# A change to a kernel

A Trainium2 kernel in Tile. Each change is traced through the code before it is run; then its result is given, and at the end why.

## The inputs

From the reference program:

~~~python
D_MODEL = 1024
BATCH = 1
SEQ = 1024
DEPTH = 1
DEC_BATCH = 1
DEC_SEQ = 64
PAST_LEN = 512
CHUNK = 64
Q_BLOCK = 128
GLA_HEADS = 4
GLA_DK = D_MODEL // 2 // GLA_HEADS
GLA_DV = D_MODEL // GLA_HEADS
GLA_QK = GLA_HEADS * GLA_DK
GLA_V = GLA_HEADS * GLA_DV
GLA_GATE_RANK = 16
GLA_GATE_TEMP = 16.0
SB_HEADS = 8
SB_DH = D_MODEL // SB_HEADS
SB_W = SB_HEADS * SB_DH
D_FF = 2816
LN_EPS = 1e-5
DN_ALPHA = (2 * DEPTH) ** 0.25
DN_BETA = (8 * DEPTH) ** -0.25
SPLITS = (GLA_QK, GLA_QK, GLA_V, GLA_V, GLA_GATE_RANK, SB_W, SB_W, SB_W, D_MODEL, D_MODEL)
D_IN = sum(SPLITS)
SPLIT_POINTS = tuple(int(v) for v in np.cumsum(SPLITS)[:-1])
kernel_name = 'gla_stickbreaking_macaron_deepnorm_stream'
_drawn_inputs = setup_inputs
def setup_inputs(seed: int = 0) -> dict:
    key = jax.random.key(seed)
    ks = iter(jax.random.split(key, 32))
    def nrm(shape, scale):
        return jax.random.normal(next(ks), shape, jnp.float32) * scale
    L = DEPTH
    return {
        'x_prompt': nrm((BATCH, SEQ, D_MODEL), 1.0),
        'x_sample': nrm((DEC_BATCH, DEC_SEQ, D_MODEL), 1.0),
        'state_gla': nrm((L, DEC_BATCH, GLA_HEADS, GLA_DK, GLA_DV), 1.0),
        'cache_sb_k': nrm((L, DEC_BATCH, PAST_LEN, SB_HEADS, SB_DH), 1.0),
        'cache_sb_v': nrm((L, DEC_BATCH, PAST_LEN, SB_HEADS, SB_DH), 1.0),
        'ffn1_w_in': nrm((L, D_MODEL, 2 * D_FF), D_MODEL ** -0.5),
        'ffn1_w_out': nrm((L, D_FF, D_MODEL), D_FF ** -0.5 * DN_BETA),
        'ln1_g': 1.0 + nrm((L, D_MODEL), 0.02),
        'ln1_b': nrm((L, D_MODEL), 0.02),
        'w_in': nrm((L, D_MODEL, D_IN), D_MODEL ** -0.5),
        'w_gla_gate_up': nrm((L, GLA_GATE_RANK, GLA_QK), GLA_GATE_RANK ** -0.5),
        'b_gla_gate': nrm((L, GLA_QK), 0.1),
        'g_gla_norm': 1.0 + nrm((L, GLA_HEADS, GLA_DV), 0.02),
        'w_gla_o': nrm((L, GLA_V, D_MODEL), GLA_V ** -0.5),
        'w_sb_o': nrm((L, SB_W, D_MODEL), SB_W ** -0.5),
        'w_out': nrm((L, D_MODEL, D_MODEL), D_MODEL ** -0.5 * DN_BETA),
        'ln2_g': 1.0 + nrm((L, D_MODEL), 0.02),
        'ln2_b': nrm((L, D_MODEL), 0.02),
        'ffn2_w_in': nrm((L, D_MODEL, 2 * D_FF), D_MODEL ** -0.5),
        'ffn2_w_out': nrm((L, D_FF, D_MODEL), D_FF ** -0.5 * DN_BETA),
        'ln3_g': 1.0 + nrm((L, D_MODEL), 0.02),
        'ln3_b': nrm((L, D_MODEL), 0.02),
    }
def setup_inputs(seed=0):
    import zlib
    import numpy as np
    out = dict(_drawn_inputs(seed))
    spreads = {}
    factors = {'cache_sb_k': 98.4,
     'g_gla_norm': 70.292,
     'ln2_g': 2.814,
     'ln2_b': 2.841,
     'ln3_g': 25.734,
     'ln3_b': 23.91,
     'cache_sb_v': 6.162}
    for name, (base, spread) in spreads.items():
        noise = np.random.default_rng([zlib.crc32(name.encode()), seed]).standard_normal(out[name].shape)
        drawn = base * np.exp(spread * noise) if base else spread * noise
        out[name] = __import__('jax').numpy.asarray(drawn.astype(out[name].dtype))
    for name, factor in factors.items():
        out[name] = (out[name] * factor).astype(out[name].dtype)
    return out
~~~

## The kernel

This version passes the check below. Parts that the changes do not touch are left out, as marked.

~~~python
from contextlib import ExitStack
from itertools import chain
import numpy as np
import concourse.bacc as bacc
import concourse.bass as bass
import concourse.tile as tile
from concourse import mybir
from concourse._compat import with_exitstack
from concourse.bass_utils import run_bass_kernel_spmd
from concourse.masks import make_identity
F32 = mybir.dt.float32
F32R = mybir.dt.float32r
U8 = mybir.dt.uint8
AF = mybir.ActivationFunctionType
ALU = mybir.AluOpType
PSUM = bass.MemoryType.PSUM
DRAM = bass.MemoryType.DRAM
P = 128
D = 1024
KT = D // P
TP = 1024
TS = 64
T = TP + TS
PAST = 512
DFF = 2816
NH = DFF // P
ALPHA = 2.0 ** 0.25
# ... lines 28 to 33 stand in the diff
SBH = 8
C_GQ, C_GK, C_GV, C_GR, C_LR = 0, 512, 1024, 2048, 3072
C_SQ, C_SK, C_SV, C_GA, C_GB = 3088, 4112, 5136, 6160, 7184
QSCALE = 128.0 ** -0.5
INV_TEMP = 1.0 / 16.0
V_LN1G, V_LN1B, V_LN2G, V_LN2B, V_LN3G, V_LN3B, V_BG, V_GN = 0, 8, 16, 24, 32, 40, 48, 52
NV = 60
def f32(ap):
    return ap.bitcast(F32)
def weave(main, filler):
    due = 0.0
    for want in main:
        due += want
        while due > 0:
            got = next(filler, None)
            if got is None:
                due = 0.0
                break
            due -= got
def drain(gen, us=None):
    for got in gen:
        if us is not None:
            us -= got
            if us <= 0:
                return
def alternate(*gens):
    gens = list(gens)
    while gens:
        for g in list(gens):
            want = next(g, None)
            if want is None:
                gens.remove(g)
            else:
                yield want
def cost(n, w):
    return n * w / 2400.0
@with_exitstack
def tile_encoder_layer(
    ctx: ExitStack,
    tc: tile.TileContext,
    x, state, cache_k, cache_v, vecs, lnrows,
    f1_in, f1_out, w_in, w_up, w_ao, w_bo, w_o, f2_in, f2_out,
    y_out, k_out, v_out, gla_p, gla_s,
# ... lines 77 to 96 stand in the diff
    nc.gpsimd.memset(ones, 1.0 / D)
# ... lines 98 to 119 stand in the diff
        nc.sync.dma_start(out=wup[:16, :], in_=w_up)
        nc.sync.dma_start(out=wup[16:, :], in_=w_up)
        wlr = wp.tile([P, 1024], F32, name="raw", tag="raw", bufs=3)
        wlr = wlr[:, : KT * 16].rearrange("p (k m) -> p k m", m=16)
        nc.sync.dma_start(
            out=wlr, in_=w_in[:, C_LR : C_LR + 16].rearrange("(k p) m -> p k m", p=P)
        )
        nc.scalar.copy(wlr2[:, :, :16], wlr)
# ... lines 128 to 134 stand in the diff
        )
        nc.vector.tensor_copy(causal, mf)
        for a in atts:
            nc.vector.memset(a, 0.0)
    def wraw(src, r0, c0):
        raw = wp.tile([P, 1024], F32, name="raw", tag="raw", bufs=3)
        rv = raw.rearrange("p (k m) -> p k m", m=256)
        nc.sync.dma_start(
            out=rv,
            in_=src[r0 : r0 + 512, c0 : c0 + 256].rearrange("(k p) m -> p k m", p=P),
        )
        return rv
    def wslot():
        wh = wp.tile([P, 1024], F32R, name="wh", tag="wh", bufs=4)
        wl = wp.tile([P, 1024], F32R, name="wl", tag="wl", bufs=4)
        return wh, wl
    def wsplit(oh, ol, src):
        nc.scalar.copy(oh, src)
        nc.gpsimd.tensor_tensor(ol, src, f32(oh), op=ALU.subtract)
    def wpair(src, c0):
        raws = [wraw(src, 0, c0), wraw(src, 512, c0)]
        out = []
        for j in range(2):
            wh, wl = wslot()
            wh = wh.rearrange("p (k m) -> p k m", m=P)
            wl = wl.rearrange("p (k m) -> p k m", m=P)
            for h in range(2):
                ks = slice(4 * h, 4 * h + 4)
# ... lines 163 to 165 left out
    def wtile(src, c0):
        raw = wp.tile([P, 1024], F32, name="raw", tag="raw", bufs=3)
        rv = raw.rearrange("p (k m) -> p k m", m=P)
        nc.sync.dma_start(out=rv, in_=src[:, c0 : c0 + P].rearrange("(k p) m -> p k m", p=P))
        wh, wl = wslot()
        wh = wh.rearrange("p (k m) -> p k m", m=P)
        wl = wl.rearrange("p (k m) -> p k m", m=P)
        for ks in (slice(0, 4), slice(4, 8)):
            wsplit(wh[:, ks, :], wl[:, ks, :], rv[:, ks, :])
        return wh, wl
    def whalves(src, c0, r0s=(0, 512)):
        out = []
        for r0 in r0s:
            rv = wraw(src, r0, c0)
            wh, wl = wslot()
            wh = wh.rearrange("p (k m) -> p k m", m=256)
            wl = wl.rearrange("p (k m) -> p k m", m=256)
            wsplit(wh, wl, rv)
            out.append((wh, wl))
        return out
    def aslot(name, w):
        th = ap.tile([P, KT, 384], F32R, name=name + "h", tag=name + "h")
        tl = ap.tile([P, KT, 384], F32R, name=name + "l", tag=name + "l")
        return th[:, :, :w], tl[:, :, :w]
    def mm3(ps, wts, act, w):
        wh, wl = wts
        xh, xl = act
        for k in range(KT):
# ... lines 194 to 201 stand in the diff
                nc.tensor.matmul(ps[:, :w], ones, t, start=(i == 0), stop=(i == len(parts) - 1))
            return ps[:, :w]
        s, sp = tmp(w, "s"), tmp(w, "s")
        nc.vector.tensor_add(s, acc[:, 0, :], acc[:, 1, :])
        for m in range(2, 5):
            nc.vector.tensor_add(s, s, acc[:, m, :])
        nc.gpsimd.tensor_tensor(sp, acc[:, 5, :], acc[:, 6, :], op=ALU.add)
        nc.gpsimd.tensor_tensor(sp, sp, acc[:, 7, :], op=ALU.add)
        nc.vector.tensor_add(s, s, sp)
        yield waits[0]
        mean = stat([s])
        parts = []
        for m in range(KT):
            nc.vector.tensor_tensor(acc[:, m, :], acc[:, m, :], mean, op=ALU.subtract)
            sq = tmp(w, "s" if m in (0, 5) else "sq")
            nc.scalar.activation(sq, acc[:, m, :], AF.Square)
            if m in (0, 5):
                parts.append(sq)
            elif m < 5:
                nc.vector.tensor_add(parts[0], parts[0], sq)
            else:
                nc.gpsimd.tensor_tensor(parts[1], parts[1], sq, op=ALU.add)
        yield waits[1]
        nc.vector.tensor_add(parts[0], parts[0], parts[1])
        var = stat(parts[:1])
        rstd = tmp(w, "r")
        nc.scalar.activation(rstd, var, AF.Sqrt, bias=eps)
        nc.vector.reciprocal(rstd, rstd)
        for m in range(KT):
            nc.vector.scalar_tensor_tensor(
                acc[:, m, :], acc[:, m, :], vec(gi + m), rstd, op0=ALU.mult, op1=ALU.mult
            )
            nc.scalar.activation(acc[:, m, :], acc[:, m, :], AF.Identity, bias=vec(bi + m))
            emit(m)
    def norm_split(c, acc, gi, bi, out, waits, after=None):
        slots = []
        def emit(m):
            if not slots:
                slots.append(out())
            oh, ol = slots[0]
# ... lines 242 to 248 stand in the diff
                emit(m)
    def ffn(X, acc, w_i, w_u, hp, pf, staged):
        hid = {}
        def gate_up(wg, wu, j, cs):
            for c in cs:
                w = CHUNKS[c][1]
                psg = mmps()
                mm3(psg, wg, X[c], w)
                yield cost(24, w)
                psu = pf.tile([P, 512], F32, name="up", tag="up", bufs=4)
                mm3(psu, wu, X[c], w)
                sg = tmp(w, "sg")
                nc.scalar.activation(sg, psg[:, :w], AF.Silu)
                nc.vector.scalar_tensor_tensor(
                    sg, sg, 0.5, psu[:, :w], op0=ALU.mult, op1=ALU.mult
                )
                hh = hp.tile([P, w], F32R, name="hh", tag=f"hh{c}", bufs=5)
                hl = hp.tile([P, w], F32R, name="hl", tag=f"hl{c}", bufs=5)
                nc.scalar.copy(hh, sg)
                nc.vector.tensor_tensor(hl, sg, f32(hh), op=ALU.subtract)
                hid[j, c] = (hh, hl)
                yield cost(24, w)
# ... lines 271 to 277 left out
        def gate_up_tiles(js, cs):
            for j in js:
                load_tiles(j, cs)
                yield from gate_up(*pairs.pop((j, cs)), j, cs)
        flip = [0]
        def out_tiles(js, cs):
            n = len(js)
            from_parts = staged and js[0] == 0
            for mp in range(KT // 2):
                raw = wp.tile([P, 1024], F32, name="raw", tag="raw", bufs=3)
# ... lines 288 to 294 left out
                wh, wl = wslot()
                wh = wh.rearrange("p (k m) -> p k m", m=256)[:, :n, :]
                wl = wl.rearrange("p (k m) -> p k m", m=256)[:, :n, :]
# ... lines 298 to 304 left out
                        ps = mmps() if flip[0] else pf.tile([P, 512], F32, name="up", tag="up", bufs=4)
# ... lines 306 to 323 left out
        def first(stage):
            for c in ALLC:
                stage(c)
                if c == 0:
                    w0 = wtile(w_i, 0), wtile(w_i, DFF)
                if c == 1:
                    pairs[1, ALLC] = wtile(w_i, P), wtile(w_i, DFF + P)
                drain(gate_up(*w0, 0, (c,)))
        def middle(extra=lambda: None):
            drain(gate_up_tiles((4,), ALLC))
            for g in range(4):
                drain(out_tiles(tuple(range(4 * g, 4 * g + 4)), ALLC))
                if g < 3:
                    drain(gate_up_tiles(range(4 * g + 5, 4 * g + 9), ALLC))
            drain(gate_up_tiles((17,), ALLC))
            extra()
            drain(gate_up_tiles((18,), (0, 1)))
            drain(out_tiles((16, 17), ALLC))
            drain(gate_up_tiles((19, 20, 21), (0, 1)))
            drain(out_tiles((18, 19, 20, 21), (0, 1)))
        def last():
            load_tiles(18, (2,))
            return chain(gate_up_tiles((18, 19, 20, 21), (2,)), out_tiles((18, 19, 20, 21), (2,)))
        return first, gate_up_tiles, middle, last
    H = [None, None, None]
    def gate_tiles(c0, dst, pairs):
        wts = [wpair(w_in, c0 + pairs[0] * 256)]
        def run():
            for i, mp in enumerate(pairs):
                w2 = wts.pop() if i == 0 else wpair(w_in, c0 + mp * 256)
                for c, (t0, w) in reversed(list(enumerate(CHUNKS))):
                    for j in range(2):
# ... lines 356 to 361 left out
                        yield cost(24, w)
        return run()
    TT = [(t0 + i, min(P, w - i), c, i) for c, (t0, w) in enumerate(CHUNKS) for i in range(0, w, P)]
    def token_major(c0, evac, cs=ALLC):
        hv = whalves(w_in, c0)
        for ti, (t0, n, c, i) in enumerate(TT):
            if c not in cs:
                continue
            ps = mmps()
            hh, hl = H[c]
            for k in range(KT):
                wh, wl = hv[k // 4]
                wh, wl = wh[:, k % 4, :], wl[:, k % 4, :]
                a, b = hh[:, k, i : i + n], hl[:, k, i : i + n]
                nc.tensor.matmul(ps[:n, :256], a, wh, start=(k == 0), stop=False)
                nc.tensor.matmul(ps[:n, :256], b, wh, start=False, stop=False)
# ... lines 378 to 426 stand in the diff
        t0, w = CHUNKS[c]
        ps = mmps()
        hh, hl = H[c]
        for k in range(KT):
            nc.tensor.matmul(ps[:32, :w], wlr2[:, k, :], hh[:, k, :], start=(k == 0), stop=False)
            nc.tensor.matmul(ps[:16, :w], wlr2[:, k, :16], hl[:, k, :], start=False, stop=(k == KT - 1))
        nc.scalar.copy(glr[:, t0 : t0 + w], ps[:32, :w])
    def gtmp(w):
        t = gp0.tile([P, 384], F32, name="gt", tag="gt", bufs=5)
        return t[:, :w]
    def gla_gates(hd, c, el):
        t0, w = CHUNKS[c]
        n64 = w // C64
        bg = vec(V_BG + hd)
        ps = mmps()
        nc.tensor.matmul(
            ps[:, :w], wup[:, hd * P : (hd + 1) * P], glr[:, t0 : t0 + w], start=True, stop=True
# ... lines 444 to 470 left out
    def gla_tiles(pool):
        return dict(
            qs=pool.tile([P, T], F32, name="qs", tag="qs"),
            q2=pool.tile([P, TP // P, C64], F32, name="q2", tag="q2"),
            kk=pool.tile([P, 9, 3 * C64], F32, name="kk", tag="kk"),
            kdt=pool.tile([P, 9, P], F32, name="kdt", tag="kdt"),
            v=pool.tile([P, 9, 256], F32, name="v", tag="v"),
            sg=gp0.tile([P, 2, T], F32, name="sg", tag="sg"),
            el=pool.tile([P, 27, 1], F32, name="el", tag="el"),
        )
    def gla_v(hd, g, cs):
        def evac(ti, n, ps):
            nc.vector.tensor_copy(g["v"][:n, ti, :], ps[:n, :256])
        yield from token_major(C_GV + hd * 256, evac, cs)
    def gla_r(hd, g, cs):
        wr = wpair(w_in, C_GR + hd * 256)
        for i in range(2):
            for c in cs:
                t0, w = CHUNKS[c]
                ps = mmps()
                mm3(ps, wr[i], H[c], w)
                nc.scalar.activation(g["sg"][:, i, t0 : t0 + w], ps[:, :w], AF.Silu)
                yield cost(24, w)
    def gla_qk(hd, g, cs):
# ... lines 495 to 497 left out
        for ci, c in enumerate(cs):
# ... lines 499 to 501 left out
            n64, np = w // C64, w // P
            pr = slice(t0 // P, t0 // P + np)
            ev, od = slice(0, 2 * np, 2), slice(1, 2 * np, 2)
# ... lines 505 to 522 left out
            k, e, d, kk = c64(ps[:, :w]), c64(enb), c64(ed), g["kk"]
# ... lines 524 to 536 left out
            yield 0.6
            tr = stps()
            nfull = 0
            for i in range(0, w, P):
                n = min(P, w - i)
                nc.tensor.transpose(tr[:n, i : i + P], ed[:, i : i + n], ident)
                if n == P:
                    nfull += 1
                else:
                    nc.scalar.copy(g["kdt"][:n, (t0 + i) // P, :], tr[:n, i : i + P])
            nc.scalar.copy(
                g["kdt"][:, t0 // P : t0 // P + nfull, :],
                tr[:, : nfull * P].rearrange("p (c t) -> p c t", t=P),
            )
# ... lines 551 to 570 stand in the diff
    def gla_attend(hd, g, want):
        qs, q2, kk, kdt, v, sg, el = (g[k] for k in ("qs", "q2", "kk", "kdt", "v", "sg", "el"))
        S = [None]
        def scores(c, i):
            t0, w = CHUNKS[c]
            n = min(P, w - i)
            p = (t0 + i) // P
            if n < P:
# ... lines 579 to 581 left out
            nc.tensor.matmul(
                aps[:C64, :C64], kk[:, p, :C64], qs[:, t0 + i : t0 + i + C64], start=True, stop=True
            )
            if n == P:
                nc.tensor.matmul(aps[:, C64:P], kk[:, p, C64:], q2[:, p, :], start=True, stop=True)
            u = pg.tile([P, 512], F32, name="u", tag="u", bufs=2)[:, :256]
            nc.tensor.matmul(u, kdt[:n, p, :], v[:n, p, :], start=True, stop=True)
            att = atts[natt[0] % NATT]
# ... lines 590 to 615 left out
        def norm(c, oc):
            t0, w = CHUNKS[c]
            s0, s1 = tmp(w, "s"), tmp(w, "s")
# ... lines 619 to 622 left out
            st = stps()
# ... lines 624 to 636 left out
        pend = None
        cur = scores(*steps[0])
        yield want
        for si, (c, i) in enumerate(steps):
# ... lines 641 to 643 left out
            if pend is not None:
                next(pend, None)
                pend = None
# ... lines 647 to 655 left out
    for hd in range(GH):
# ... lines 657 to 663 left out
        drain(fill)
# ... lines 665 to 678 left out
        hi, lo = dst
        nc.scalar.copy(hi, ps)
        nc.vector.tensor_tensor(lo, ps, f32(hi), op=ALU.subtract)
# ... lines 682 to 684 left out
        for c, (t0, w) in enumerate(CHUNKS):
# ... lines 686 to 693 left out
        for c, (t0, w) in enumerate(CHUNKS):
# ... lines 695 to 714 left out
        for n0, n1 in zip(cuts, cuts[1:]):
# ... lines 716 to 722 left out
        for t, fill in ((kneg, 1.0), (w, 0.0)):
# ... lines 724 to 758 left out
        kc = wp.tile([P, 1024], F32, name="raw", tag="raw", bufs=3).rearrange("p (j n) -> p j n", n=PAST)
# ... lines 760 to 774 left out
        js = slice(j * P, (j + 1) * P)
# ... lines 776 to 784 left out
        for t0, n, c, i in TT + [(None,) * 4]:
# ... lines 786 to 806 left out
    drain(sb_qk(0, qk))
    drain(sb_v(0, v))
    for hd in range(SBH):
# ... lines 810 to 821 left out
        if hd in gates:
            fills.append(gate_tiles(*gates[hd]))
            total += 21.8 * len(gates[hd][2])
        fill = chain(*fills)
        weave(sb_attend(hd, *qk, v, cache, total / 20.0), fill)
        drain(fill)
# ... lines 828 to 833 left out
    acc = [None, None, None]
# ... lines 835 to 843 left out
        t0, w = CHUNKS[c]
        oh, ol = dst
        for k in range(0, KT, 2):
            raw = wp.tile([P, 1024], F32, name="raw", tag="raw", bufs=3)
# ... lines 848 to 854 left out
        for mp in range(KT // 2):
# ... lines 856 to 864 left out
        t0, w = CHUNKS[c]
# ... lines 866 to 902 left out
    def norm2(c, after=None):
        def out():
            H2[c] = slot(f"X{c}")(c)
            return H2[c]
        return norm_split(c, acc[c], V_LN2G, V_LN2B, out, WAITS[3 + c], after)
    load_a(0, slot_b)
    drain(bridge)
    load_a(1, slot("X2"))
    part = branch_a((0, 1))
    drain(part, 20.0)
    load_b(0)
    drain(part, 15.0)
    load_b(1)
    drain(part)
    drain(branch_b((0, 1), {0: slot_b, 1: slot("X2")}))
    part = project_out((0, 1))
    drain(part, 30.0)
    load_a(2, slot("X0"))
    drain(part)
    part = branch_a((2,))
    drain(part, 6.0)
    load_b(2)
    weave(norm2(0, part), part)
    part = branch_b((2,), {2: slot_b})
    weave(norm2(1), part)
    drain(part)
    drain(project_out((2,)))
    bp_close()
    hp, hp_close = open_pool("hp2")
    pf, pf_close = open_pool("pf2", space=PSUM)
    def y_slot(name):
        return ap.tile([P, KT * 384], F32, name="y" + name, tag=name)
    def norm3(c, gain, bias, rows):
        t0, w = CHUNKS[c]
        for j, i in enumerate(range(0, w, P)):
            n = min(P, w - i)
            ps = []
            for h in range(2):
                ps.append(pf.tile([P, 512], F32, name="up", tag="up", bufs=4))
# ... lines 942 to 945 left out
            st = tp.tile([P, 2, 6], F32, name="bn", tag="bn", bufs=2)
# ... lines 947 to 955 left out
            for h in range(2):
# ... lines 957 to 961 left out
                eng = nc.vector if c == 2 else nc.gpsimd
# ... lines 963 to 965 left out
    first, gate_up_tiles, middle, last = ffn(H2, acc, f2_in, f2_out, hp, pf, False)
    fill = gate_up_tiles((0, 1, 2, 3), (0, 1))
    weave(norm2(2), fill)
    drain(fill)
    drain(gate_up_tiles((0, 1, 2, 3), (2,)))
    middle()
    fill = last()
    gb = y_slot("X0h")
    for j, r in enumerate((V_LN3G, V_LN3B)):
        nc.sync.dma_start(
            out=gb[:, j * D : (j + 1) * D],
            in_=lnrows[j].partition_broadcast(P),
        )
    gain, bias = gb[:, :D], gb[:, D : 2 * D]
    weave(chain(norm3(0, gain, bias, y_slot("X0l")), norm3(1, gain, bias, y_slot("X1h"))), fill)
    drain(fill)
    drain(norm3(2, gain, bias, y_slot("X1l")))
# ... lines 983 to 988 stand in the diff
    w_in, w_gla_gate_up, b_gla_gate, g_gla_norm, w_gla_o, w_sb_o, w_out, ln2_g, ln2_b,
    ffn2_w_in, ffn2_w_out, ln3_g, ln3_b,
):
    rows = [ln1_g, ln1_b, ln2_g, ln2_b, ln3_g, ln3_b, b_gla_gate, g_gla_norm]
    ins = {
        "x": np.concatenate([np.asarray(x_prompt)[0], np.asarray(x_sample)[0]], axis=0).T,
        "state": np.asarray(state_gla)[0, 0],
        "cache_k": np.asarray(cache_sb_k)[0, 0].reshape(PAST, D).T,
# ... lines 997 to 1004 stand in the diff
        "w_bo": np.asarray(w_sb_o)[0],
        "w_o": np.asarray(w_out)[0],
        "f2_in": np.asarray(ffn2_w_in)[0],
        "f2_out": np.asarray(ffn2_w_out)[0],
    }
    outs = {
        "y": (T, D),
        "k_new": (D, T),
        "v_new": (T, D),
# ... lines 1014 to 1018 left out
    aps += [nc.dram_tensor(n, s, F32, kind="ExternalOutput").ap() for n, s in outs.items()]
# ... lines 1020 to 1024 left out
    y, kn, vn = res["y"], res["k_new"].T, res["v_new"]
# ... lines 1026 to 1036 left out
~~~

## The check

Each version is built for the chip and then run in the instruction-level simulator with its race detector on. The run must end, and the outputs must be finite and agree with the reference within bounds. A version can fail by a data race, a semaphore race, a deadlock, NaN or inf, wrong values, a read of memory that it has not written, or a refusal by the build. The simulator fills memory that was never written with NaN and refuses most reads of bytes that still belong to an earlier tile. Tile gives a tile its slot at its first write; tiles of one tag take their slots in the order in which the code first writes them, while other ready work may be reordered; a deadlock over slots is found when the kernel is built.

## Change 1, to the kernel above

~~~diff
--- before.py
+++ after.py
@@ -28,6 +28,9 @@
 EPS = 1e-5
 CHUNKS = [(0, 384), (384, 384), (768, 320)]
 ALLC = (0, 1, 2)
+HW = 272
+NP = NH // 2
+KH = [(0, 4), (4, 4), (8, 3)]
 WAITS = [(3.0, 7.0), (2.0, 10.0), (2.0, 7.0), (3.0, 10.0), (8.0, 13.0), (4.5, 13.0)]
 C64 = 64
 GH = 4
@@ -77,20 +80,17 @@
 ):
     nc = tc.nc
     cp = ctx.enter_context(tc.tile_pool(name="cp", bufs=1))
-    wp = ctx.enter_context(tc.tile_pool(name="wp", bufs=1))
-    tp = ctx.enter_context(tc.tile_pool(name="tp", bufs=1))
-    ap = ctx.enter_context(tc.tile_pool(name="ap", bufs=1))
     dr = ctx.enter_context(tc.tile_pool(name="dr", bufs=1, space=DRAM))
-    pm = ctx.enter_context(tc.tile_pool(name="pm", bufs=3, space=PSUM))
     pst = ctx.enter_context(tc.tile_pool(name="pst", bufs=1, space=PSUM))
     def open_pool(name, **kw):
-        pool = tc.tile_pool(name=name, bufs=1, **kw)
+        pool = tc.tile_pool(name=name, bufs=1, reuse_waits="tile", **kw)
         return pool.__enter__(), lambda: pool.__exit__(None, None, None)
     d_h = dr.tile([D, T], F32, name="d_h")
     d_oa = dr.tile([D, T], F32, name="d_oa")
     d_ob = dr.tile([D, T], F32, name="d_ob")
     d_ga = dr.tile([D, T], F32, name="d_ga")
     d_gb = dr.tile([D, T], F32, name="d_gb")
+    d_hc = [dr.tile([P, 2, NP, 2 * HW], F32, name=f"d_hc{i}") for i in range(7)]
     ident = cp.tile([P, P], F32, name="ident")
     make_identity(nc, ident)
     ones = cp.tile([P, P], F32, name="ones")
@@ -98,22 +98,19 @@
     eps = cp.tile([P, 1], F32, name="eps")
     nc.gpsimd.memset(eps, EPS)
     vc = cp.tile([P, NV], F32, name="vc")
-    BUFS = {"s": 4, "sq": 3, "sg": 2, "r": 1}
+    temps = [None, None]
+    TW = [384]
     def tmp(w, tag):
-        t = tp.tile([P, 384], F32, name=tag, tag=tag, bufs=BUFS[tag])
+        pool, bufs = temps
+        t = pool.tile([P, TW[0]], F32, name=tag, tag=tag, bufs=bufs[tag])
         return t[:, :w]
     def mmps():
-        return pm.tile([P, 512], F32, name="mm", tag="mm")
+        return pm.tile([P, 512], F32, name="mm", tag="mm", bufs=3)
     def stps():
         return pst.tile([P, 512], F32, name="st", tag="st")
     def vec(i):
         return vc[:, i : i + 1]
-    wup = cp.tile([32, 512], F32, name="wup")
-    wlr2 = cp.tile([P, KT, 32], F32R, name="wlr2")
-    scan_mask = cp.tile([P, 384], F32, name="scan_mask")
-    causal = cp.tile([P, P], U8, name="causal")
     NATT = 3
-    atts = [cp.tile([P, P], F32, name=f"att{i}", tag=f"att{i}") for i in range(NATT)]
     def load_vectors():
         nc.sync.dma_start(out=vc, in_=vecs)
     def gla_constants():
@@ -128,7 +125,7 @@
         nc.vector.tensor_tensor(wlr2[:, :, 16:], wlr, f32(wlr2[:, :, :16]), op=ALU.subtract)
         nc.gpsimd.memset(scan_mask, 1.0)
         nc.gpsimd.memset(scan_mask.rearrange("p (c t) -> p c t", t=C64)[:, :, 0:1], 0.0)
-        mf = tmp(P, "r")
+        mf = tp.tile([P, 384], F32, name="r", tag="r")[:, :P]
         nc.gpsimd.memset(mf, 1.0)
         nc.gpsimd.affine_select(
             out=mf, in_=mf, pattern=[[1, P]], compare_op=ALU.is_ge, fill=0.0, base=0, channel_multiplier=-1
@@ -194,8 +191,7 @@
             nc.tensor.matmul(ps[:, :w], wh[:, k, :], xh[:, k, :], start=(k == 0), stop=False)
             nc.tensor.matmul(ps[:, :w], wh[:, k, :], xl[:, k, :], start=False, stop=False)
             nc.tensor.matmul(ps[:, :w], wl[:, k, :], xh[:, k, :], start=False, stop=(k == KT - 1))
-    def layer_norm(c, acc, gi, bi, emit, waits):
-        w = CHUNKS[c][1]
+    def layer_norm(w, acc, gi, bi, emit, waits):
         def stat(parts):
             ps = stps()
             for i, t in enumerate(parts):
@@ -242,7 +238,8 @@
             nc.scalar.copy(oh[:, m, :], acc[:, m, :])
             eng = nc.gpsimd if m % 2 else nc.vector
             eng.tensor_tensor(ol[:, m, :], acc[:, m, :], f32(oh[:, m, :]), op=ALU.subtract)
-        yield from layer_norm(c, acc, gi, bi, emit if after is None else lambda m: None, waits)
+        w = CHUNKS[c][1]
+        yield from layer_norm(w, acc, gi, bi, emit if after is None else lambda m: None, waits)
         if after is not None:
             drain(after)
             for m in range(KT):
@@ -378,49 +375,430 @@
                 nc.tensor.matmul(ps[:n, :256], a, wl, start=False, stop=(k == KT - 1))
             evac(ti, n, ps)
             yield cost(24, 256)
-    hp, hp_close = open_pool("hp")
-    pf, pf_close = open_pool("pf", space=PSUM)
-    xp, xp_close = open_pool("xp")
+    NPROD = 7
+    ORDER = {0: (0, 1, 5, 3, 2, 4, 6), 1: (2, 3, 4, 6, 0, 1, 5)}
+    ws, ws_close = open_pool("ws")
+    xa, xa_close = open_pool("xa")
+    xb, xb_close = open_pool("xb")
+    pq, pq_close = open_pool("pq", space=PSUM)
+    p1, p1_close = open_pool("p1", side="right")
+    def wform(src, n, eng):
+        wh = ws.tile([P, 4, P], F32R, name="wh", tag="wh", bufs=6)[:, :n, :]
+        wl = ws.tile([P, 4, P], F32R, name="wl", tag="wl", bufs=6)[:, :n, :]
+        nc.scalar.copy(wh, src)
+        eng.tensor_tensor(wl, src, f32(wh), op=ALU.subtract)
+        return wh, wl
+    def in_forms(A):
+        def add(a, b):
+            t = ws.tile([P, 4, P], F32, name="sm", tag="sm", bufs=2)
+            nc.vector.tensor_tensor(t, a, b, op=ALU.add)
+            return t
+        a11, a12, a21, a22 = A
+        yield wform(a11, 4, nc.gpsimd)
+        yield wform(a12, 4, nc.gpsimd)
+        s1 = add(a21, a22)
+        s2 = add(a11, s1)
+        yield wform(s2, 4, nc.vector)
+        yield wform(s1, 4, nc.vector)
+        f7 = wform(add(a11, a21), 4, nc.vector)
+        f6 = add(a12, s2)
+        yield f7
+        yield wform(a22, 4, nc.gpsimd)
+        yield wform(f6, 4, nc.vector)
+    def ahead(gen, n):
+        from collections import deque
+        q = deque()
+        done = [False]
+        def pull():
+            if not done[0]:
+                try:
+                    q.append(next(gen))
+                except StopIteration:
+                    done[0] = True
+        for _ in range(n):
+            pull()
+        while q:
+            yield q.popleft()
+            pull()
+    def load_in(j, g):
+        raw = ws.tile([P, 1024], F32, name="raw", tag="raw", bufs=3)
+        r0 = (2 * j + g) * P
+        nc.sync.dma_start(out=raw, in_=f1_in[r0 : r0 + P, :])
+        v = raw.rearrange("p (k m) -> p k m", m=P)
+        return [v[:, :4], v[:, 4:]]
+    def load_gate_up(j):
+        return load_in(j, 0) + load_in(j, 1)
+    XC = {
+        c: [(xa, xb)[c].tile([P, 2, 4 * HW], F32R, name=f"xc{i}", tag=f"xc{i}") for i in range(NPROD)]
+        for c in range(2)
+    }
+    RAW = {(0, 0): 3, (0, 1): 4, (1, 1): 2, (1, 0): 5}
+    b12 = {}
+    def low(c, i):
+        return f32(XC[c][i])[:, 1, :]
+    def split(hi, lo, src, eng):
+        nc.scalar.copy(hi, src)
+        eng.tensor_tensor(lo, src, f32(hi), op=ALU.subtract)
+    def load_x(c, j, t):
+        t0 = (2 * c + t) * HW
+        nc.sync.dma_start(
+            out=low(c, RAW[j, t]).rearrange("p (k w) -> p k w", w=HW),
+            in_=x[j * 512 : (j + 1) * 512, t0 : t0 + HW].rearrange("(k p) w -> p k w", p=P),
+        )
+    def plain_x(c, j, t, eng):
+        i = {(0, 0): 0, (1, 0): 1, (1, 1): 6}.get((j, t))
+        if i is None:
+            tag = ("st", "hd")[c]
+            b12[c] = [p1.tile([P, 4 * HW], F32R, name="b12", tag=tag, bufs=3) for _ in range(2)]
+            hi, lo = b12[c]
+        else:
+            hi, lo = XC[c][i][:, 0, :], XC[c][i][:, 1, :]
+        split(hi, lo, low(c, RAW[j, t]), eng)
+    def combine_x(c, eng):
+        eng.tensor_tensor(low(c, 3), low(c, 3), low(c, 4), op=ALU.subtract)
+        eng.tensor_tensor(low(c, 4), low(c, 2), low(c, 4), op=ALU.subtract)
+        eng.tensor_tensor(low(c, 2), low(c, 2), low(c, 3), op=ALU.add)
+        eng.tensor_tensor(low(c, 5), low(c, 2), low(c, 5), op=ALU.subtract)
+        t = XC[c][2]
+        nc.scalar.mul(t[:, 0, :], low(c, 2), -1.0)
+        nc.vector.scalar_tensor_tensor(
+            t[:, 1, :], low(c, 2), -1.0, f32(t[:, 0, :]), op0=ALU.mult, op1=ALU.subtract
+        )
+        for i in (3, 4, 5):
+            split(XC[c][i][:, 0, :], XC[c][i][:, 1, :], low(c, i), eng)
+    def ev(tag):
+        return p1.tile([P, 2, HW], F32, name=tag, tag=tag)
+    hid = {}
+    def hidden(j):
+        if j not in hid:
+            hid[j] = p1.tile([P, 4 * HW], F32, name="hd", tag="hd", bufs=3).rearrange(
+                "p (t c w) -> p t c w", t=2, c=2
+            )
+        return hid[j]
+    def mm4(o, w, xh, xl, start, stop):
+        kw = dict(skip_group_check=True)
+        wh, wl = w
+        for k in range(4):
+            s = slice(k * HW, (k + 1) * HW)
+            nc.tensor.matmul(o, wh[:, k, :], xh[:, s], start=(start and k == 0), stop=False, **kw)
+            nc.tensor.matmul(o, wh[:, k, :], xl[:, s], start=False, stop=False, **kw)
+            nc.tensor.matmul(o, wl[:, k, :], xh[:, s], start=False, stop=(stop and k == 3), **kw)
+    def plain_gate_up(j, c, forms):
+        h = hidden(j)
+        def xs(jj, t):
+            i = {(0, 0): 0, (1, 0): 1, (1, 1): 6}.get((jj, t))
+            return b12[c] if i is None else (XC[c][i][:, 0, :], XC[c][i][:, 1, :])
+        banks = []
+        for g in range(2):
+            bank = pq.tile([P, 2, 512], F32, name="qb", tag="qb", bufs=2)
+            banks.append(bank)
+            w = forms[2 * g : 2 * g + 2]
+            for t in range(2):
+                for jj in range(2):
+                    mm4(bank[:, t, :HW], w[jj], *xs(jj, t), start=(jj == 0), stop=(jj == 1))
+            if g == 0:
+                g1 = ev("g1")
+                nc.scalar.activation(g1, bank[:, :, :HW], AF.Silu)
+        nc.vector.scalar_tensor_tensor(
+            h[:, :, c, :], g1, 0.5, banks[1][:, :, :HW], op0=ALU.mult, op1=ALU.mult
+        )
+    def gate_up(j, forms):
+        h = hidden(j)
+        a = pq.tile([P, 2, 512], F32, name="qa", tag="qa")
+        b = None
+        s1, u2, u3, g1, g2, v = (ev(n) for n in ("s1", "u2", "u3", "g1", "g2", "v"))
+        for i in range(NPROD):
+            w = next(forms)
+            if i in (1, 3):
+                b = pq.tile([P, 2, 512], F32, name="qb", tag="qb", bufs=2)
+            bank = a if i in (0, 2, 4, 5) else b
+            for c in range(2):
+                t = XC[c][i]
+                mm4(bank[:, c, :HW], w, t[:, 0, :], t[:, 1, :], start=i in (0, 1, 3), stop=True)
+            ps = bank[:, :, :HW]
+            if i == 0:
+                nc.scalar.copy(s1, ps)
+            elif i == 1:
+                nc.vector.tensor_tensor(g1, s1, ps, op=ALU.add)
+                nc.scalar.activation(g1, g1, AF.Silu)
+            elif i == 2:
+                nc.scalar.copy(u2, ps)
+            elif i == 4:
+                nc.scalar.copy(u3, ps)
+                nc.vector.tensor_tensor(v, u3, b[:, :, :HW], op=ALU.add)
+            elif i == 5:
+                nc.vector.scalar_tensor_tensor(h[:, 0], g1, -0.5, ps, op0=ALU.mult, op1=ALU.mult)
+            elif i == 6:
+                nc.vector.tensor_tensor(g2, u2, ps, op=ALU.add)
+                nc.scalar.activation(g2, g2, AF.Silu)
+                nc.vector.scalar_tensor_tensor(h[:, 1], v, -0.5, g2, op0=ALU.mult, op1=ALU.mult)
+            yield
+    def hidden_forms(p):
+        lo, hi = hid.pop(2 * p), hid.pop(2 * p + 1)
+        send = []
+        def flush():
+            while send:
+                i, st = send.pop()
+                nc.scalar.dma_start(out=d_hc[i][:, :, p, :], in_=f32(st).rearrange("p (c e) -> p c e", c=2))
+        def out(i, src, neg=False):
+            flush()
+            st = p1.tile([P, 4 * HW], F32R, name="st", tag="st", bufs=3)
+            v = st.rearrange("p (c h w) -> p c h w", c=2, h=2)
+            if neg:
+                nc.scalar.mul(v[:, :, 0, :], src, -1.0)
+                nc.vector.scalar_tensor_tensor(
+                    v[:, :, 1, :], src, -1.0, f32(v[:, :, 0, :]), op0=ALU.mult, op1=ALU.subtract
+                )
+            else:
+                nc.scalar.copy(v[:, :, 0, :], src)
+                nc.gpsimd.tensor_tensor(v[:, :, 1, :], src, f32(v[:, :, 0, :]), op=ALU.subtract)
+            send.append((i, st))
+        def two(a, b, op):
+            t = p1.tile([P, 2, HW], F32, name="ht", tag="ht", bufs=3)
+            nc.vector.tensor_tensor(t, a, b, op=op)
+            return t
+        b11, b12_, b21, b22 = lo[:, 0], lo[:, 1], hi[:, 0], hi[:, 1]
+        out(0, b11)
+        yield
+        n1 = two(b11, b12_, ALU.subtract)
+        out(1, b21)
+        yield
+        out(3, n1)
+        t2 = two(b22, n1, ALU.add)
+        yield
+        t4 = two(t2, b21, ALU.subtract)
+        out(5, t4)
+        yield
+        out(2, t2, True)
+        yield
+        out(4, two(b22, b12_, ALU.subtract))
+        yield
+        out(6, b22)
+        flush()
+        yield
+    gate = load_in(0, 0)
+    for jt in ((0, 0), (1, 0), (0, 1), (1, 1)):
+        load_x(0, *jt)
+    up = load_in(0, 1)
+    forms = []
+    forms.append(wform(gate[0], 4, nc.gpsimd))
+    plain_x(0, 0, 0, nc.vector)
+    forms.append(wform(gate[1], 4, nc.gpsimd))
+    plain_x(0, 1, 0, nc.vector)
+    plain_x(0, 0, 1, nc.vector)
+    plain_x(0, 1, 1, nc.vector)
+    forms += [wform(t, 4, nc.gpsimd) for t in up]
+    plain_gate_up(0, 0, forms)
+    for jt in ((0, 0), (1, 0), (0, 1), (1, 1)):
+        load_x(1, *jt)
+    for jt in ((0, 0), (1, 0), (0, 1), (1, 1)):
+        plain_x(1, *jt, nc.vector)
+    plain_gate_up(0, 1, forms)
+    forms = [wform(t, 4, nc.gpsimd) for t in load_gate_up(1)]
+    plain_gate_up(1, 0, forms)
+    combine_x(0, nc.vector)
+    plain_gate_up(1, 1, forms)
+    combine_x(1, nc.gpsimd)
+    js = range(2, NH)
+    forms = ahead((f for j in js for f in in_forms(load_gate_up(j))), 4)
+    pend = hidden_forms(0)
+    for j in js:
+        for _ in gate_up(j, forms):
+            next(pend, None)
+        if j % 2:
+            drain(pend)
+            pend = hidden_forms(j // 2)
+    drain(pend)
+    p1_close()
+    xb_close()
+    xa_close()
+    pq_close()
+    f2, f2_close = open_pool("f2")
+    pq, pq_close = open_pool("pq", space=PSUM)
+    acp, acp_close = open_pool("acp", side="right")
+    acc = [acp.tile([P, KT, 2 * HW], F32, name=f"acc{c}", tag=f"acc{c}") for c in range(2)]
+    lnp, lnp_close = open_pool("lnp", side="right")
+    temps[:] = lnp, {"s": 3, "sq": 2, "r": 1}
+    TW[0] = HW
+    A = {}
+    for ij in ((0, 0), (0, 1), (1, 1)):
+        A[ij] = f2.tile([P, 4, NP * P], F32, name="a%d%d" % ij, tag="a%d%d" % ij)
+    hf = {}
+    def load_hf(c, s, part):
+        i = ORDER[c][s]
+        if (c, s) not in hf:
+            par = (7 * c + s) % 2
+            hf[c, s] = f2.tile([P, NP, 2, HW], F32R, name=f"hf{par}", tag=f"hf{par}")
+        t = hf[c, s].rearrange("p k h w -> p k (h w)")
+        nc.sync.dma_start(out=f32(t[:, part, :]), in_=d_hc[i][:, c, part, :])
+    def load_block(ij):
+        for mp in range(4):
+            r0 = ((2 * ij[0] + ij[1]) * 4 + mp) * P
+            nc.sync.dma_start(out=A[ij][:, mp, :], in_=f1_out[r0 : r0 + P, :])
+    def load_acc(c):
+        for m in range(0, KT, 2):
+            nc.sync.dma_start(
+                out=acc[c][:, m : m + 2, :],
+                in_=x[m * P : (m + 2) * P, c * 2 * HW : (c + 1) * 2 * HW].rearrange("(k p) w -> p k w", p=P),
+            )
+    most, rest, whole = slice(0, NP - 1), slice(NP - 1, NP), slice(0, NP)
+    load_hf(0, 0, most)
+    load_block((0, 0))
+    load_hf(0, 1, most)
+    A[1, 0] = f2.tile([P, 4, NP * P], F32, name="a10", tag="a10")
+    load_block((0, 1))
+    load_hf(0, 0, rest)
+    load_hf(0, 1, rest)
+    load_acc(0)
+    load_block((1, 1))
+    load_block((1, 0))
+    FROM = {0: (0, 0), 1: (0, 1), 2: (0, 0), 3: (1, 1), 4: (1, 0), 5: (1, 1), 6: (0, 1)}
+    def units(c, s):
+        if (c, s) == (0, 0):
+            return [(mp, kh) for kh in KH for mp in range(4)]
+        return [(mp, kh) for mp in range(4) for kh in KH]
+    def out_forms():
+        n = 0
+        for c in range(2):
+            for s, i in enumerate(ORDER[c]):
+                if c == 1 and s in (2, 3, 4):
+                    load_block({2: (0, 0), 3: (1, 1), 4: (0, 1)}[s])
+                for mp, (k0, kn) in units(c, s):
+                    def blk(ij):
+                        return A[ij][:, mp, k0 * P : (k0 + kn) * P].rearrange("p (k m) -> p k m", m=P)
+                    def plus(a, b):
+                        nc.vector.tensor_tensor(blk(a), blk(a), blk(b), op=ALU.add)
+                    if c == 0 and i == 2:
+                        plus((0, 0), (1, 1))
+                    n += 1
+                    yield wform(blk(FROM[i]), kn, nc.vector if n % 5 in (1, 3) else nc.gpsimd)
+                    if c == 0:
+                        if i == 5:
+                            plus((1, 1), (1, 0))
+                        elif i == 3:
+                            plus((1, 0), (0, 0))
+                        elif i == 4:
+                            plus((0, 1), (0, 0))
+    def outs():
+        forms = ahead(out_forms(), 4)
+        banks = [None] * 4
+        fresh = [[True] * 4, [True] * 4]
+        for c in range(2):
+            seen = set()
+            def onto(m, h, ps, op):
+                a = acc[c][:, m, h * HW : (h + 1) * HW]
+                if (m, h) not in seen:
+                    seen.add((m, h))
+                    nc.vector.scalar_tensor_tensor(a, a, ALPHA, ps, op0=ALU.mult, op1=op)
+                else:
+                    nc.vector.tensor_tensor(a, a, ps, op=op)
+            for s, i in enumerate(ORDER[c]):
+                if (c, s) != (0, 0) and (c, s) != (1, 6):
+                    load_hf(*((c, s + 1) if s < 6 else (1, 0)), whole)
+                t = hf[c, s]
+                if c == 0 and s == 3:
+                    load_acc(1)
+                on_a = i in (0, 2, 4) or (c == 1 and i == 1)
+                new = i not in (2, 4, 1) if c == 0 else i not in (4, 1)
+                bank = None
+                for mp, (k0, kn) in units(c, s):
+                    wh, wl = next(forms)
+                    if k0 == 0:
+                        if on_a:
+                            if banks[mp] is None:
+                                banks[mp] = pq.tile([P, 512], F32, name=f"a{mp}", tag=f"a{mp}")
+                            bank = banks[mp]
+                        else:
+                            bank = pq.tile([P, 512], F32, name="b", tag="b", bufs=3)
+                    if on_a:
+                        bank = banks[mp]
+                    o = bank[:, :HW]
+                    acc_on = on_a and not new
+                    for k in range(kn):
+                        kk = k0 + k
+                        kw = dict(skip_group_check=True)
+                        xh, xl = t[:, kk, 0, :], t[:, kk, 1, :]
+                        nc.tensor.matmul(o, wh[:, k, :], xh, start=(kk == 0 and not acc_on), stop=False, **kw)
+                        nc.tensor.matmul(o, wh[:, k, :], xl, start=False, stop=False, **kw)
+                        nc.tensor.matmul(o, wl[:, k, :], xh, start=False, stop=(kk == NP - 1), **kw)
+                    if k0 + kn == NP:
+                        m = 2 * mp
+                        add, sub = ALU.add, ALU.subtract
+                        if i == 0:
+                            if c == 0:
+                                onto(m, 0, o, add)
+                            else:
+                                onto(m, 1, o, add)
+                                onto(m + 1, 0, o, sub)
+                                onto(m + 1, 1, o, sub)
+                        elif i == 1:
+                            onto(m, 0, o, add)
+                        elif i == 2:
+                            onto(m, 1, o, add)
+                        elif i == 3:
+                            onto(m, 1, o, add)
+                            onto(m + 1, 1, o, sub)
+                        elif i == 4:
+                            onto(m + 1, 0, o, sub)
+                            onto(m + 1, 1, o, sub)
+                        elif i == 5:
+                            onto(m + 1, 0, o, sub)
+                        else:
+                            onto(m, 1, o, add)
+                    yield c, cost(3 * kn, HW)
+    allouts = outs()
+    load_vectors()
+    first = []
+    for c, us in allouts:
+        if c == 1:
+            first.append(us)
+            break
+    fill = chain(first, (us for _, us in allouts))
+    H = [None, None, None]
     X = [None, None, None]
-    acc = [None, None, None]
-    def stage(c):
-        t0, w = CHUNKS[c]
-        xh, xl = aslot(f"X{c}", w)
-        for k in range(0, KT, 2):
-            xt = xp.tile([P, 2, 384], F32, name="xt", tag="xt", bufs=8)[:, :, :w]
-            nc.sync.dma_start(
-                out=xt, in_=x[k * P : (k + 2) * P, t0 : t0 + w].rearrange("(k p) w -> p k w", p=P)
-            )
-            nc.scalar.copy(xh[:, k : k + 2, :], xt)
-            nc.vector.tensor_tensor(
-                xl[:, k : k + 2, :], xt, f32(xh[:, k : k + 2, :]), op=ALU.subtract
-            )
-        X[c] = (xh, xl)
-    first, gate_up_tiles, middle, last = ffn(X, acc, f1_in, f1_out, hp, pf, True)
-    first(stage)
-    xp_close()
-    acp, acp_close = open_pool("acp", side="right")
-    for c in ALLC:
-        acc[c] = acp.tile([P, KT, CHUNKS[c][1]], F32, name=f"acc{c}", tag=f"acc{c}")
-    def finish1(c):
-        t0, w = CHUNKS[c]
-        def out():
-            H[c] = aslot(f"X{c}", w)
-            return H[c]
-        yield from norm_split(c, acc[c], V_LN1G, V_LN1B, out, WAITS[c])
+    class View:
+        def __init__(self, t0, w):
+            self.c = t0 // (2 * HW)
+            self.t0, self.w = t0 - self.c * 2 * HW, w
+        def __getitem__(self, idx):
+            _, m, _ = idx
+            return acc[self.c][:, m, self.t0 : self.t0 + self.w]
+    def norm1(t0, w, emit, waits):
+        yield from layer_norm(w, View(t0, w), V_LN1G, V_LN1B, emit, waits)
         for m in range(0, KT, 4):
             nc.sync.dma_start(
                 out=d_h[m * P : (m + 4) * P, t0 : t0 + w].rearrange("(k p) w -> p k w", p=P),
-                in_=acc[c][:, m : m + 4, :],
+                in_=View(t0, w)[:, slice(m, m + 4), :],
             )
-    load_vectors()
-    drain(gate_up_tiles((1, 2, 3), ALLC))
-    middle(gla_constants)
-    fill = last()
-    weave(alternate(finish1(0), finish1(1)), fill)
+    def split1(t0, w, m, lo_eng):
+        c = next(c for c, (a, n) in enumerate(CHUNKS) if a <= t0 < a + n)
+        a = t0 - CHUNKS[c][0]
+        oh, ol = (t[:, m, a : a + w] for t in H[c])
+        src = View(t0, w)[:, m, :]
+        nc.scalar.copy(oh, src)
+        lo_eng.tensor_tensor(ol, src, f32(oh), op=ALU.subtract)
+    nothing = lambda m: None
+    weave(chain(norm1(0, HW, nothing, (20.0, 9.0)), norm1(HW, HW, nothing, (9.0, 9.0))), fill)
     drain(fill)
-    pf_close()
-    hp_close()
+    pq_close()
+    lnp_close()
+    f2_close()
+    ws_close()
+    wp, wp_close = open_pool("wp")
+    tp, tp_close = open_pool("tp")
+    ap, ap_close = open_pool("ap")
+    mc, mc_close = open_pool("mc")
+    pm, pm_close = open_pool("pm", space=PSUM)
+    for c in ALLC:
+        H[c] = aslot(f"X{c}", CHUNKS[c][1])
+    for t0, w in ((0, 384), (384, 160)):
+        for m in range(KT):
+            split1(t0, w, m, nc.gpsimd if m % 2 else nc.vector)
+    wup = mc.tile([32, 512], F32, name="wup")
+    wlr2 = mc.tile([P, KT, 32], F32R, name="wlr2")
+    scan_mask = mc.tile([P, 384], F32, name="scan_mask")
+    causal = mc.tile([P, P], U8, name="causal")
+    atts = [mc.tile([P, P], F32, name=f"att{i}", tag=f"att{i}") for i in range(NATT)]
     gp0, gp0_close = open_pool("gp0")
     glr = gp0.tile([32, T], F32, name="glr")
     def low_rank(c):
@@ -551,20 +929,26 @@
     def gla_early(g):
         low_rank(0)
         yield 2.6
-        low_rank(1)
-        yield 2.6
-        yield from gla_v(0, g, (0, 1))
-        yield from gla_qk(0, g, (0, 1))
-        yield from gla_r(0, g, (0, 1))
+        yield from gla_v(0, g, (0,))
+        yield from gla_qk(0, g, (0,))
+        yield from gla_r(0, g, (0,))
+    def emit1(t0, w):
+        def emit(m):
+            split1(t0, w, m, nc.gpsimd if m % 2 else nc.vector)
+        return emit
+    temps[:] = tp, {"s": 4, "sq": 3, "sg": 2, "r": 1}
+    TW[0] = 384
+    gla_constants()
     g = gla_tiles(gp0)
     fill = gla_early(g)
-    weave(finish1(2), fill)
+    weave(chain(norm1(544, 224, emit1(544, 224), (3.0, 6.0)), norm1(768, 320, emit1(768, 320), (3.0, 6.0))), fill)
     acp_close()
     drain(fill)
+    low_rank(1)
     low_rank(2)
-    drain(gla_v(0, g, (2,)))
-    drain(gla_qk(0, g, (2,)))
-    drain(gla_r(0, g, (2,)))
+    drain(gla_v(0, g, (1, 2)))
+    drain(gla_qk(0, g, (1, 2)))
+    drain(gla_r(0, g, (1, 2)))
     gp1, gp1_close = open_pool("gp1")
     pg, pg_close = open_pool("pg", space=PSUM)
     natt = [0]
@@ -983,6 +1367,11 @@
     pf_close()
     hp_close()
     ac2_close()
+    mc_close()
+    ap_close()
+    tp_close()
+    wp_close()
+    pm_close()
 def kernel(
     x_prompt, x_sample, state_gla, cache_sb_k, cache_sb_v,
     ffn1_w_in, ffn1_w_out, ln1_g, ln1_b,
@@ -997,8 +1386,10 @@
         "cache_v": np.asarray(cache_sb_v)[0, 0].reshape(PAST, D),
         "vecs": np.concatenate([np.asarray(r).reshape(-1, P) for r in rows], axis=0).T,
         "lnrows": np.concatenate([np.asarray(ln3_g), np.asarray(ln3_b)], axis=0),
-        "f1_in": np.asarray(ffn1_w_in)[0],
-        "f1_out": np.asarray(ffn1_w_out)[0],
+        "f1_in": np.asarray(ffn1_w_in)[0]
+        .reshape(KT, P, 2, NH, P).transpose(3, 2, 1, 0, 4).reshape(NH * 2 * P, D),
+        "f1_out": np.asarray(ffn1_w_out)[0]
+        .reshape(NP, 2, P, 4, 2, P).transpose(4, 1, 3, 2, 0, 5).reshape(16 * P, NP * P),
         "w_in": np.asarray(w_in)[0],
         "w_up": np.asarray(w_gla_gate_up)[0],
         "w_ao": np.asarray(w_gla_o)[0],
~~~

### Trace

1. Hunks in order.
- Constants: HW=272, NP=11, KH=[(0,4),(4,4),(8,3)].
- Pools: wp, tp, ap and pm move later. `open_pool` gains `reuse_waits="tile"`. Seven DRAM tiles `d_hc` are added.
- `tmp` takes its pool from `temps`. `mmps` states bufs=3. The constants wup, wlr2, scan_mask, causal and atts move to `mc`, and `mf` takes tag "r" of tp directly.
- `layer_norm` takes a width instead of a chunk index.
- FFN 1 is replaced. Pools are ws (raw 3, wh 6, wl 6, sm 2), xa/xb (seven `xc` tiles each), pq (qa 1, qb 2, two banks each) and p1 (st 3, hd 3, ht 3, single-slot g1, g2, s1, u2, u3, v). A second phase uses f2, acp, lnp and a new pq, then come the norm and H.
- `gla_early` covers chunk 0, then chunks 1 and 2 follow. Closes are added at the end. The host reorders f1_in and f1_out.

2. Host layout of f1_in. The transpose (3,2,1,0,4) gives rows (j, g, p) and columns (k, m). `load_in(j, g)` takes rows (2j+g)*128, viewed as "p (k m)". Tile j=21, g=1 takes rows 5504 to 5631 of 5632. The index is right.

3. First-phase space per partition. XC: 2*7*2*1088*4 = 121856 B. ws: 3*4096 + 6*2048 + 6*2048 + 2*2048 = 40960. p1: st 3*4352 = 13056, hd 13056, six evacuation tiles of 2176 = 13056, ht 3*2176 = 6528, together 45696. cp: 512 + 512 + 32 + 256 = 1312. The sum is 209824 B. The Trainium skill's SBUF page gives about 208 KiB usable, 212992 B. This fits by 3168 B. PSUM: pst 1, qa 2, qb 4, so 7 of 8 banks.

4. Do the seven products give the right halves? `combine_x` makes l3 = B11-B12, l4 = B22-B12, form 2 = -(B11-B12+B22) and l5 = B11-B12+B22-B21. Bank a holds P0, then P0+P2, then +P4, then +P5. Bank b holds P1, then on a new tile P3, then P3+P6.
- g1 = P0+P1 = A11B11+A12B21.
- g2 = (P0+P2)+(P3+P6) = A11B12+A12B22.
- v = P0+P2+P4+P3 = -(A21B12+A22B22).
- The last a value is -(A21B11+A22B21).
Both negative values meet the factor -0.5. The algebra holds.

5. Do the accumulate flags lose a partial sum? Each `[P, 2, 512]` tile spans two banks and each c or t sits in its own one. `start` is set at i 0, 1 and 3 only, on a bank whose earlier sum is already evacuated or on a new tile. The PSUM page of the Trainium skill says that start clears a whole bank's bits, and no other open group is in that bank. Closed.

6. Tag sm, bufs=2, takes s1, s2, a11+a21 and f6. f6 reads s2 while it needs a slot. The sum a11+a21 was last read by `wform` before f6 is written, so its slot is free, while s2 keeps the other. With slots taken from the free ones at the first write, this does not block. Tags wh/wl: `ahead(…, 4)` keeps at most about five forms live against six slots.

7. Tag hd, bufs=3, in the prologue. Two sources draw on it: `hidden(j)`, tag "hd", and for c=1 `tag = ("st", "hd")[c]` with `for _ in range(2)`. First writes in code order:
- `plain_gate_up(0, 0, …)`: its scalar_tensor_tensor writes hidden(0). hd tile 1.
- `plain_x(1, 0, 1, …)`: the split writes b12[1][0] and b12[1][1]. hd tiles 2 and 3.
- `plain_gate_up(0, 1, …)` writes hidden(0) again and reads both b12[1] tiles.
- `plain_gate_up(1, 0, …)`: its scalar_tensor_tensor writes hidden(1). hd tile 4.
For c=0 the pair goes to tag st, two of three slots, with no competitor before `hidden_forms(0)`.

8. Which of the three hd slots can tile 4 get? hidden(0) is read by `hidden_forms(0)`, whose first trip runs after gate_up(2), past the whole prologue. The b12[1] tiles are read again by `plain_gate_up(1, 1, forms)`, at jj=0, t=1, once for g=0 and once for g=1. So tile 4 waits either for the last of those matmuls or for `hidden_forms(0)`.

9. Can those matmuls run while the write of hidden(1) waits? The qb tiles, two slots:
- (0,0): q1, q2. (0,1): q3, q4. All are released after both hidden(0) writes.
- (1,0): q5 (g=0) and q6 (g=1). q5 is freed by the Silu that writes g1. q6 is read by the scalar_tensor_tensor that writes hidden(1), which waits, so q6 stays held.
- (1,1): q7 (g=0) takes q5's slot, and its matmuls run, the b12[1] reads for g=0 included. q8 (g=1) needs q6's or q7's slot.
q7 is freed by the Silu of (1,1), which writes a fresh tile of tag g1.

10. Does that Silu have a slot? `ev(tag)` calls `p1.tile([P, 2, HW], F32, name=tag, tag=tag)` and p1 is opened with bufs=1, so g1 has one slot. The g1 tile of (1,0) is still to be read by the same waiting scalar_tensor_tensor. So the Silu of (1,1) waits, q7 stays held, q8 has no slot and the g=1 matmuls of (1,1) cannot start.

11. The ring: hidden(1)'s write waits for b12[1]'s release. That waits for the g=1 matmuls of (1,1). Those wait for a qb slot, held by q6 (the same write) and by q7, whose Silu waits for g1, held by the same write. Could reordering open it? Between the two calls stands only `combine_x(0, …)`, which touches neither hd, qb nor g1. The other exit, hidden_forms(0), reads hidden(0) and might be hoisted. Its outputs take tag st, whose free third slot admits the first `out(0, b11)`. Its next st slots need b12[0] released, which happens once the (1,0) matmuls have run, so those are available too. But hidden_forms unpacks both `lo` and `hi`: `out(1, b21)` reads hi, which is hidden(1), and ht tile n1 precedes `two(b22, n1)`, which reads hidden(1) as well. st tiles are written in code order: out(0), then out(1), which is blocked. `out(3, n1)` is the third and reads lo only through n1, while `out(4, two(b22, b12_))` is the last reader of lo and also needs b22. That instruction itself needs hidden(1), so hidden(0) cannot be released first. The second exit is closed.

12. Remaining places, briefly. Second-phase PSUM: pst 1, a0 to a3 4, b 3, exactly 8 banks. `load_hf` alternates hf0 and hf1 by parity of 7c+s, and c=1, s=0 has parity 1 after s=6 of c=0, parity 0, so neighbours never share a slot. d_hc is written by the scalar queue's DMA and read by the sync queue, two queues that the dependency through the DRAM tile has to order. d_hc is fully covered for p 0 to 10. H is allocated before split1 writes it, and columns 544 to 1087 come from emit1. No earlier failure is seen there.

13. Weighing. Operands look legal, the first-phase space fits, and the arithmetic checked is right. The hd tag needs four tiles live at once with three slots, and the single g1 slot plus the two qb slots turn that wait into a closed ring on every schedule. It would be met when the kernel is built, before any value is computed. The forecast is a deadlock over slots.

Verdict before the run: it deadlocks (chance of passing: 6 in 100).

### Result

The version deadlocked.

~~~text
DeadlockException: Deadlock detected!
Tile hd_385 (needed by I-486, InstTensorScalarPtr from kernel.py::502) is waiting for a slot of tag 'hd' (without tag= or offset=, a tile's tag is its name) of pool 'p1' (bufs=3); all of that tag's slots are held by b12_258, b12_259, hd_148.
Tile qb_550 (needed by I-551, InstMatmult from kernel.py::483) is waiting for a slot of tag 'qb' (without tag= or offset=, a tile's tag is its name) of pool 'pq' (bufs=2); all of that tag's slots are held by qb_437, qb_499.
Tile g1_548 (needed by I-549, InstActivation from kernel.py::501) is waiting for a slot of tag 'g1' (without tag= or offset=, a tile's tag is its name) of pool 'p1' (bufs=1); all of that tag's slots are held by g1_435.
Tile raw_1028 (needed by I-1029, InstDMACopy from kernel.py::426) is waiting for a slot of tag 'raw' (without tag= or offset=, a tile's tag is its name) of pool 'ws' (bufs=3); all of that tag's slots are held by raw_1026, raw_783, raw_785.
Tile sm_933 (needed by I-934, InstTensorTensor from kernel.py::394) is waiting for a slot of tag 'sm' (without tag= or offset=, a tile's tag is its name) of pool 'ws' (bufs=2); all of that tag's slots are held by sm_856, sm_858.
Tile wh_821 (needed by I-823, InstTensorCopy from kernel.py::388) is waiting for a slot of tag 'wh' (without tag= or offset=, a tile's tag is its name) of pool 'ws' (bufs=6); all of that tag's slots are held by wh_377, wh_381, wh_628, wh_640, wh_748, wh_787.
Tile qa_897 (needed by I-908, InstMatmult from kernel.py::483) is waiting for a slot of tag 'qa' (without tag= or offset=, a tile's tag is its name) of pool 'pq' (bufs=1); all of that tag's slots are held by qa_613.
If the tiles on a line above must be live at the same time, raise bufs= for their tag or give some of them another tag.
  line 1411, in kernel: with tile.TileContext(nc) as tc:
~~~

## Trying a fix

Steps 7 to 11 found this: `hd_385` is hidden(1), held out by `b12_258`, `b12_259` and `hd_148` (hidden(0)); `qb_550` and `g1_548` close the ring. The pair for c=1 should take one `hd` slot and the third `st` slot, which stands free.

~~~diff
--- before.py
+++ after.py
@@ -449,6 +449,6 @@
         i = {(0, 0): 0, (1, 0): 1, (1, 1): 6}.get((j, t))
         if i is None:
-            tag = ("st", "hd")[c]
-            b12[c] = [p1.tile([P, 4 * HW], F32R, name="b12", tag=tag, bufs=3) for _ in range(2)]
+            tags = (("st", "st"), ("st", "hd"))[c]
+            b12[c] = [p1.tile([P, 4 * HW], F32R, name="b12", tag=tag, bufs=3) for tag in tags]
             hi, lo = b12[c]
         else:
~~~

In the prologue `hd` now holds hidden(0), one b12[1] tile and hidden(1), and `st` holds three b12 tiles, all released before the streamed forms need them. No byte is added. The second phase is the risk: ws 40960, f2 137984, acp 34816, lnp 6528 and cp 1312 sum to 221600 B, above 212992, though the build had not complained of it. Races after the first fault are also untested. Passing is somewhat likelier than not. Chance of passing: 66 in 100.

The patched version was refused by the build.

~~~text
DOES NOT COMPILE: [INTERNAL_ERROR] [NCC_INLA001] Unhandled exception with message: === BIR verification failed ===
Reason: Instruction output is consumed by FP32r matmult I-717 but is not rounded to FP32r
Instruction: I-119
Opcode: DMACopy
Instruction Source: (DMACopy: I-119)Source Kernel "kernel:"File "kernel.py",line 444
Output index: 0
Argument AP:
Access Pattern: [[2176,128],[272,4],[1,272]]
Offset: 1088
Memory Location: {xc2_102}@SB<0,60832>(128x8704)#Internal DebugInfo: <xc2_102||[128, 2, 1088]>
[cut]
~~~

### A second try, on top of the first

The first fault is gone: scheduling finished, and the build's verifier shows another fault that the deadlock hid. The log, cut after this instruction, names DMACopy `I-119` into `xc2_102` at offset 1088. That is `load_x`, which writes `low(c, 2)` through `f32(...)`; the FP32r matmul `I-717` reads that tile. `split` later rewrites the half, but the unrounded writer of the same tile is still refused. The adds in `combine_x` make the same slip. Here neither the DMA of x nor the adds of `combine_x` may write the `xc` tiles through an F32 view. So x stays in F32 tiles that take the xc4 and xc5 slots first, and the last combination goes to a free `st` slot; the patch also fills `hf` by `scalar.copy` from `raw`, idle in that phase.

~~~diff
--- before.py
+++ after.py
@@ -433,8 +433,12 @@
         for c in range(2)
     }
+    XR = {
+        c: [(xa, xb)[c].tile([P, 2, 4 * HW], F32, name=f"xr{i}", tag=f"xc{i}") for i in (4, 5)]
+        for c in range(2)
+    }
     RAW = {(0, 0): 3, (0, 1): 4, (1, 1): 2, (1, 0): 5}
     b12 = {}
     def low(c, i):
-        return f32(XC[c][i])[:, 1, :]
+        return XR[c][i // 4][:, i % 2, :]
     def split(hi, lo, src, eng):
         nc.scalar.copy(hi, src)
@@ -459,5 +463,6 @@
         eng.tensor_tensor(low(c, 4), low(c, 2), low(c, 4), op=ALU.subtract)
         eng.tensor_tensor(low(c, 2), low(c, 2), low(c, 3), op=ALU.add)
-        eng.tensor_tensor(low(c, 5), low(c, 2), low(c, 5), op=ALU.subtract)
+        l5 = p1.tile([P, 4 * HW], F32, name="l5", tag="st", bufs=3)
+        eng.tensor_tensor(l5, low(c, 2), low(c, 5), op=ALU.subtract)
         t = XC[c][2]
         nc.scalar.mul(t[:, 0, :], low(c, 2), -1.0)
@@ -465,6 +470,6 @@
             t[:, 1, :], low(c, 2), -1.0, f32(t[:, 0, :]), op0=ALU.mult, op1=ALU.subtract
         )
-        for i in (3, 4, 5):
-            split(XC[c][i][:, 0, :], XC[c][i][:, 1, :], low(c, i), eng)
+        for i, src in ((3, low(c, 3)), (4, low(c, 4)), (5, l5)):
+            split(XC[c][i][:, 0, :], XC[c][i][:, 1, :], src, eng)
     def ev(tag):
         return p1.tile([P, 2, HW], F32, name=tag, tag=tag)
@@ -631,5 +636,8 @@
             hf[c, s] = f2.tile([P, NP, 2, HW], F32R, name=f"hf{par}", tag=f"hf{par}")
         t = hf[c, s].rearrange("p k h w -> p k (h w)")
-        nc.sync.dma_start(out=f32(t[:, part, :]), in_=d_hc[i][:, c, part, :])
+        for k in range(part.start, part.stop):
+            raw = ws.tile([P, 1024], F32, name="raw", tag="raw", bufs=3)[:, : 2 * HW]
+            nc.sync.dma_start(out=raw, in_=d_hc[i][:, c, k, :])
+            nc.scalar.copy(t[:, k, :], raw)
     def load_block(ij):
         for mp in range(4):
~~~

No pool grows. Forms 2 and 3 leave the xc4 slot before form 4 is written there; form 4 and `l5` leave xc5 before form 5. For its slot `l5` waits only for the b12[0] matmuls, which need nothing of it. A `raw` landing holds 544 of 1024 columns, and copying values already rounded changes none. The copies wait only for earlier matmuls. What remains is a further refusal behind the cut log, or a race or wrong value, as no run has reached the simulator. Chance of passing: 72 in 100.

The patched version passed the check.

The run shows that the patched version builds and agrees with the reference; it was not run on a chip. The patch cures both faults, but no run tested the `load_hf` hunk alone. It gives up one DMA per part for one DMA and one copy per index `k`, through three `raw` slots. These statements are wrong. "`split` later rewrites the half": for `xc2` the `scalar_tensor_tensor` of `combine_x` does. "form 4 and `l5` leave xc5": `l5` lies in `st`, and what leaves xc5 are the sources `low(c, 4)` and `low(c, 5)` from which the two are made. "The copies wait only for earlier matmuls": they also wait for their DMA.

## Why change 1 failed

Two rules decide the case. The first is the one that the deadlock message states: a tile waits while all slots of its tag are held by tiles still needed, so a reader that would free one must not itself need a tile that the waiting instruction has to release. Before the change the staged input had its own tag `xt` with eight slots, and the hidden tiles their own tags `hh{c}` and `hl{c}`, so no temporary tile took a hidden tile's slot.

The second comes from the build's verifier, as its message puts it for a DMA from the input `x`: the output, which an FP32r matmul consumes, must be rounded to FP32r. In the refused version a later instruction did write a rounded value over the same bytes, and the refusal came all the same. Before the change `xt` was an F32 tile, and `nc.scalar.copy` and `nc.vector.tensor_tensor` wrote `xh` and `xl` as F32R. The change let x land in the low halves of the matmul tiles through an F32 view.

On a chip. The build stops while the instructions are being ordered, so no program exists and nothing reaches a chip.

The trace in hindsight. Steps 7 to 11 decided the first fault. One statement there is false. Step 8: "whose first trip runs after gate_up(2)". `next(pend, None)` sits inside `for _ in gate_up(j, forms)`, so the first trip follows the first of the seven products of j=2. The ring is unaffected, since that trip cannot release hidden(0).

Step 13's "Operands look legal" is refuted by the second run: the trace never asked which dtype each writer of a matmul tile has. Step 3 counts the first phase rightly, 209824 B, but step 12 counts only PSUM for the second. Its SBUF pools sum to 221600 B, above the 212992 B of step 3, and the patched version, which adds no space there, still built. So 212992 B was not the limit that this build applied.

Recounted and right: the seven products, and 8 banks in the second phase. Step 6's claim that sm does not block by itself fits the code and the passing run. No step rested on left-out lines.

To carry over. When a change lends a tag's slots to temporary tiles, count every tile of that tag alive at the next first write. Then check whether the readers that would free a slot need, directly or through other instructions, a slot of any tag that cannot be freed until the blocked instruction has run. For a tile that an FP32r matmul reads, check the dtype of every write into it, DMAs included.
